# A change to a kernel

A Trainium2 kernel in Tile. Each change is traced through the code before it is run; then its result is given, and at the end why.

## The inputs

From the reference program:

~~~python
D_MODEL = 1024
BATCH = 1
SEQ = 256
DEPTH = 2
CTX_LEN = 256
GRID_W = 64
HEAD_DIM = 64
N_HEADS = 8
N_KV_HEADS = 2
GQA = N_HEADS // N_KV_HEADS
ATTN_WIDTH = N_HEADS * HEAD_DIM
KV_WIDTH = N_KV_HEADS * HEAD_DIM
WINDOW = 128
ATTN_BLOCK = 128
ATTN_SCALE = HEAD_DIM ** -0.5
ROPE_BASE = 10000.0
CONV_WIDTH = D_MODEL // 4
GM_WIDTH = D_MODEL // 4
GM_GROUPS = 4
GM_HEAD = GM_WIDTH // GM_GROUPS
CHUNK = 128
MIX_WIDTH = ATTN_WIDTH + CONV_WIDTH + GM_WIDTH
IN_WIDTH = ATTN_WIDTH + 2 * KV_WIDTH + 3 * CONV_WIDTH + 2 * GM_WIDTH
SPLIT_POINTS = (ATTN_WIDTH,
                ATTN_WIDTH + KV_WIDTH,
                ATTN_WIDTH + 2 * KV_WIDTH,
                ATTN_WIDTH + 2 * KV_WIDTH + CONV_WIDTH,
                ATTN_WIDTH + 2 * KV_WIDTH + 2 * CONV_WIDTH,
                ATTN_WIDTH + 2 * KV_WIDTH + 3 * CONV_WIDTH,
                ATTN_WIDTH + 2 * KV_WIDTH + 3 * CONV_WIDTH + GM_WIDTH)
N_GROUPS = 4
EXP_PER_GROUP = 8
TOP_K = 2
MOE_BLOCK = 128
def setup_inputs(seed=0):
    out = dict(first_inputs(seed))
    for name, value in second_inputs(seed + 1).items():
        if name != "x":
            out[name + "_2"] = value
    return out
def setup_inputs(seed=0):
    import zlib
    import numpy as np
    out = dict(_drawn_inputs(seed))
    spreads = {}
    factors = {'attn_sink': 8.0,
     'gm_bs': 5.396,
     'b_rg': 6.98,
     'b_re': 3.906,
     'swa_sinks_2': 8.0,
     'ssm_norm_w_2': 3.565,
     'norm_xq_w_2': 8.0,
     'norm_mem_w_2': 8.0}
    for name, (base, spread) in spreads.items():
        noise = np.random.default_rng([zlib.crc32(name.encode()), seed]).standard_normal(out[name].shape)
        drawn = base * np.exp(spread * noise) if base else spread * noise
        out[name] = __import__('jax').numpy.asarray(drawn.astype(out[name].dtype))
    for name, factor in factors.items():
        out[name] = (out[name] * factor).astype(out[name].dtype)
    return out
~~~

## The kernel

This version passes the check below. Parts that the changes do not touch are left out, as marked.

~~~python
import math
from collections import deque
from contextlib import ExitStack
from functools import partial
import numpy as np
import concourse.bass as bass
import concourse.tile as tile
from concourse import mybir
from concourse.bass import ds
import concourse._compat as _compat
def _warn_once_fixed(msg, *args, **kwargs):
    pass
# ... lines 13 to 24 left out
D = 1024
# ... lines 26 to 37 left out
def make_plan(caps, order):
    lists = {"b": [], "m": [], "s": []}
    p = 0
    while p < len(caps):
# ... lines 42 to 45 left out
        else:
            n = P // c
            assert caps[p:p + n] == [c] * n
            lists["m" if c == 64 else "s"].append((c, list(range(p, p + n)), 0))
            p += n
    groups, blocks, stages = [], [], []
    for i, pat in enumerate(order):
        ids = list(range(len(groups), len(groups) + len(pat)))
        groups += [lists[ch].pop(0) for ch in pat]
        blocks.append(ids)
        seq = [(z, g) for z in "ABC" for g in ids]
        if i == 0:
            a, b = ids
            seq = [("A", a), ("B", a), ("A", b), ("C", a), ("B", b), ("C", b)]
        stages += [(i, z, g) for z, g in seq]
    assert not any(lists.values())
    return groups, blocks, stages
def constants():
    f = np.float32
    i = np.arange(P)
    out = {}
    ident = np.eye(P, dtype=f)
    tri = np.concatenate([(i[:, None] <= i[None, :]).astype(f), np.ones((P, 384), f)], 1)
    mA = np.where(i[None, :] > i[:, None], f(NEG), f(0))
    mB = np.where(i[None, :] < i[:, None], f(NEG), f(0))
    mC = np.where(i[None, :] <= i[:, None], f(NEG), f(0))
    sel2 = np.zeros((P, 2), f)
    for j in range(4):
        sel2[32 * j, 0] = 1
        sel2[32 * j + 1, 1] = 1
    iota = np.tile(np.arange(256, dtype=f), (P, 1))
    rcol = np.stack([i, i % 64, i % 32, i + 128], 1).astype(f)
    w4 = np.tile(np.array([4, 3, 2, 1], f), (P, 1))
    w8 = np.tile(np.arange(8, 0, -1).astype(f), (P, 1))
    col = np.stack([31 - i + np.where(i < NSTATIC, 1 << 20, 0), i], 1).astype(f)
    cap4 = np.tile(np.array(CAPS[4], f), (P, 1))
    cap2 = np.tile(np.array(CAPS[2], f), (P, 1))
    out["cst_a"] = np.concatenate([ident, sel2, iota, rcol, w4, w8, col, cap4, cap2], 1)
    out["cst_m"] = np.concatenate([mA, mB, mC, tri], 1)
    def rot(half):
        r = np.zeros((P, P), f)
        for k in range(P):
            if k % (2 * half) < half:
                r[k, k + half] = -1
            else:
                r[k, k - half] = 1
        return r.T.copy()
    dup = [np.zeros((P, P), f) for _ in range(2)]
    for q in range(2):
        for m in range(P):
            dup[q][64 * q + m % 64, m] = 1
    freqs = (np.float32(10000.0) ** (-np.arange(16, dtype=f) / f(16))).astype(f)
    t = np.arange(S)
    row, colp = (t // 64).astype(f), (t % 64).astype(f)
    ang = np.zeros((P, S), f)
    for d in range(P):
        pos = row if d % 64 < 32 else colp
        ang[d] = pos * freqs[d % 16]
    out["cst_1"] = np.concatenate([rot(16), dup[0], dup[1], np.cos(ang), np.sin(ang)], 1)
    inv = (f(1.0) / (f(10000.0) ** (np.arange(0, 64, 2, dtype=f) / f(64)))).astype(f)
    ang2 = np.zeros((P, S), f)
    for d in range(P):
        ang2[d] = t.astype(f) * inv[d % 32]
    out["cst_2"] = np.concatenate([rot(32), dup[0], dup[1], np.cos(ang2), np.sin(ang2)], 1)
    return {k: np.ascontiguousarray(v, dtype=f) for k, v in out.items()}
def row_b(ap, n):
    return bass.AP(tensor=ap.tensor, offset=ap.offset, ap=[[0, P], [1, n]])
class Stream:
    UNIT = 2048
    def __init__(self, nc):
        self.nc = nc
        self.free = {}
        self.q, self.ready, self.n = deque(), deque(), 0
# ... lines 119 to 124 stand in the diff
        self.q.append((fn, level))
        self.pump()
    def pump(self):
        while self.q:
            fn, level = self.q[0]
            lv = [i for i in range(level, -1, -1) if self.free.get(i)]
            if not lv:
                return
            self.q.popleft()
            slot = self.free[lv[0]].popleft()
            t = slot[0].tile([P, self.UNIT], F32, name=f"wu{self.n}", tag=slot[1], bufs=1)
            self.n += 1
            fn(t)
            self.ready.append((t, slot))
    def get(self):
        assert self.ready, "stream empty"
# ... lines 141 to 147 stand in the diff
        for k0 in range(0, ks, per):
            kk = min(per, ks - k0)
            def fn(t, k0=k0, kk=kk):
                with queue or ExitStack():
                    i = (self.nc.gpsimd if queue else self.nc.sync).dma_start(
                        t[:, :kk * n].rearrange("p (k f) -> p k f", k=kk),
                        src[k0 * P:(k0 + kk) * P].rearrange("(k p) f -> p k f", p=P)).ins
                if not queue:
                    self.last = i
            self.push(fn, level)
    def push_ex(self, src, reg, k0, per, n):
        def fn(t):
            r = reg()
            self.last = self.nc.sync.dma_start(
                t[:, :per * n].rearrange("p (k f) -> p k f", k=per),
                src[ds(r, 1), k0 * P:(k0 + per) * P, :].rearrange("o (k p) f -> p (o k) f", p=P)).ins
        self.push(fn, 2)
    def get_kn(self, ks, n):
        per = self.UNIT // n
        units, views = [], []
        for k0 in range(0, ks, per):
            u = self.get()
            units.append(u)
            for k in range(min(per, ks - k0)):
                views.append(u[0][:, k * n:(k + 1) * n])
        return views, units
class Pair:
    def __init__(self, hi, lo):
        self.hi, self.lo = hi, lo
    def __getitem__(self, ix):
# ... lines 178 to 183 stand in the diff
        self.uid = 0
        self.modT, self.bada, self.plans = {}, {}, {}
    def rpool(self, name):
        return self.tc.tile_pool(name=name, bufs=1, side="right")
    def nm(self, s):
        self.uid += 1
        return f"{s}_{self.uid}"
    def ev(self, out, in_, scale=None, bias=None, eng=None):
        nc = self.nc
        n = in_.free_size()
        if eng is None:
            eng = "act" if self.ld["act"] <= self.ld["dve"] else "dve"
        self.ld[eng] += n + 150
        if eng == "act":
            if scale is None and bias is None:
                nc.scalar.copy(out, in_)
            else:
                nc.scalar.activation(out, in_, AF.Identity, scale=1.0 if scale is None else scale,
                                     bias=0.0 if bias is None else bias)
        else:
            if scale is None and bias is None:
                nc.vector.tensor_copy(out, in_)
            elif bias is None:
                nc.vector.tensor_scalar(out, in_, scale, None, op0=OP.mult)
            else:
                nc.vector.tensor_scalar(out, in_, scale, bias, op0=OP.mult, op1=OP.add)
    def pt(self, tag="mm", shape=None, dt=F32):
        return self.ps.tile(shape or [P, 512], dt, name=self.nm("ps" + tag), tag=tag,
                            bufs={"mm": 4, "t": 2, "s": 2}[tag])
    def mm(self, out, lhsT, rhs, start, stop):
        return self.nc.tensor.matmul(out, lhsT, rhs, start=start, stop=stop).ins
    def mm3(self, out, lhsT, rhs, start, stop):
        self.mm(out, lhsT.hi, rhs.hi, start, False)
        self.mm(out, lhsT.hi, rhs.lo, False, False)
        return self.mm(out, lhsT.lo, rhs.hi, False, stop)
    def pair(self, pool, shape, name, bufs=1):
        return Pair(*(pool.tile(shape, F32R, name=self.nm(name + z), tag=name + z, bufs=bufs) for z in "hl"))
    def split(self, out, src, eng="dve", hi_eng="act"):
        if hi_eng == "act":
            self.nc.scalar.copy(out.hi, src)
        else:
            self.nc.vector.tensor_copy(out.hi, src)
        e = self.nc.vector if eng == "dve" else self.nc.gpsimd
        e.tensor_tensor(out.lo, src, out.hi.bitcast(F32), op=OP.subtract)
        self.ld["act" if hi_eng == "act" else "dve"] += src.free_size() + 150
        if eng == "dve":
            self.ld["dve"] += src.free_size() + 150
    def get_split(self, n=256):
        ws = self.ws
        u = ws.get()
        if self.wsp:
            p = self.pair(self.wsp, [P, ws.UNIT], "wsplit", bufs=2)
        else:
            p = Pair(*(self.wb.tile([P, ws.UNIT], F32R, name=self.nm("wsplit"), tag=f"ws1_{self.wbi + z}", bufs=1)
                       for z in range(2)))
            self.wbi = 2 - self.wbi
        self.split(p, u[0], eng="dve")
        ws.done([u])
        return [p[:, k * n:(k + 1) * n] for k in range(ws.UNIT // n)]
    def tr(self, out, in_):
        n = in_.shape[0]
        self.nc.tensor.transpose(out, in_, self.ident[0:n, 0:n])
    def setup(self, es):
        nc, tc = self.nc, self.tc
        a = self.a
        cp = es.enter_context(tc.tile_pool(name="const", bufs=1))
        self.cp = cp
        crow = cp.tile([16, P], F32, name="crow")
        nc.sync.dma_start(crow[0:8, :], a["c"].rearrange("o (k p) -> (o k) p", p=P))
        nc.sync.dma_start(crow[8:16, :], a["c_ctx"].rearrange("(k p) -> k p", p=P))
        ca = cp.tile([P, a["cst_a"].shape[1]], F32, name="cst_a_sb")
# ... lines 255 to 279 left out
        with self.rpool("cst_tmp") as tp:
# ... lines 281 to 301 left out
    def ln_norm(self, pool, mv):
# ... lines 303 to 307 left out
        nb = pool.tile([P, 1], F32, name=self.nm("nb"), tag="nb", bufs=4)
        nc.vector.tensor_scalar(nb, mv[:, 0:1], rs, -1.0, op0=OP.mult, op1=OP.mult)
        return rs, nb
# ... lines 311 to 319 left out
    def push_cols(self, w, c0, c1, level=0):
        for c in range(c0, c1, 256):
            self.ws.push_kn(w[:, c:c + 256], KD, 256, level)
    def push_ada(self, l, n0, n1, level=0):
        for n in range(n0, n1):
            self.ws.push_kn(self.a["w_ada"][l][:, n * 512:(n + 1) * 512], KD, 512, level)
# ... lines 326 to 332 left out
    def ada_chunk(self, l, n, pool):
        nc = self.nc
        ps = self.pt("mm")
        w, units = self.ws.get_kn(KD, 512)
# ... lines 337 to 339 left out
        self.ws.done(units)
# ... lines 341 to 404 left out
    def softmax_pair(self, pool, sps, nk, scale, sink, P_out):
# ... lines 406 to 412 left out
        if sink is not None:
# ... lines 414 to 416 left out
            es = sm("es")
            nc.vector.tensor_tensor(es, sink, m, op=OP.subtract)
            nc.scalar.activation(es, es, AF.Exp)
# ... lines 420 to 429 left out
        if sink is not None:
            nc.vector.tensor_tensor(den, den, es, op=OP.add)
# ... lines 432 to 434 left out
    def gqa_attention(self, pool, qT, kdup, v, q0, keys, masks, sinkB, scale, out, gate=None, more=None):
# ... lines 436 to 441 left out
        for kv in range(2):
            PT = pool.tile([P, nk, 2, 2, P], F32, name=self.nm("PT"), tag="PT", bufs=1)
            for cc in range(2):
                c = 2 * kv + cc
                sps = []
                for par in range(2):
# ... lines 448 to 451 left out
                    sps.append(ps)
# ... lines 453 to 459 left out
                self.softmax_pair(pool, sps, nk * P, scale, None if sinkB is None else sinkB[:, 2 * c:2 * c + 2],
# ... lines 461 to 475 left out
        if gate is None:
# ... lines 477 to 481 left out
    def block1_layer(self, l, acc, hT, fill, after):
        nc, tc, a = self.nc, self.tc, self.a
        last = l == 1
        NT = 2 if last else 4
        N = NT * P
        es = ExitStack()
        e2 = ExitStack()
        mp = e2.enter_context(tc.tile_pool(name=f"mix{l}", bufs=1))
        mixT = mp.tile([P, KD, N], F32, name=f"mixT{l}")
        pq = nc.scalar if last else nc.sync
        wr = mp.tile([P, KD, 36], F32, name=f"wr{l}")
        pq.dma_start(wr[:, :, 0:4], a["w_rg"][l].rearrange("(k p) f -> p k f", p=P))
        pq.dma_start(wr[:, :, 4:36], a["w_re"][l].rearrange("(k p) f -> p k f", p=P))
        br = mp.tile([P, 36], F32, name=f"br{l}")
        pq.dma_start(br[:, 0:4], row_b(a["b_rg"][l], 4))
        pq.dma_start(br[:, 4:36], row_b(a["b_re"][l], 32))
        lgc, lbc = (self.rows_to_cols(mp, a[n][l].rearrange("(k p) -> k p", p=P), KD, n, pq)
                    for n in ("ln1_g", "ln1_b"))
        self.dense_in(l, last, NT, hT, fill, mixT)
        if l == 0:
            self.wb, self.wbi = self.wb_es.enter_context(self.rpool("wb")), 0
            self.ws.add(1, self.wb, self.SLOTS[1])
        else:
            self.hT1_es.close()
        mid = None
        if last:
            self.km = self.s2_es.enter_context(self.rpool("km"))
# ... lines 509 to 515 left out
        lp = es.enter_context(self.rpool(f"lp{l}"))
        logits = lp.tile([P, NT, 36], F32, name=f"logits{l}")
        tok = self.pair(es.enter_context(self.rpool(f"tokp{l}")), [P, NT, D], f"tok{l}")
        G2 = lp.tile([P, 1 if last else 2, D], F32, name=f"G2_{l}")
        def slots2():
            self.ws.add(2, es.enter_context(self.rpool(f"wc{l}")), self.SLOTS[2][l])
# ... lines 522 to 524 left out
        self.dense_out(l, last, NT, acc, mixT, wr, br, lgc, lbc, logits, tok, G2, mid)
        e2.close()
        if last:
            self.sp2 = self.s2_es.enter_context(tc.tile_pool(name="b2s", bufs=1))
        else:
            slots2()
        self.moe(l, NT, lp, tok, logits, acc, G2)
        self.ws.drop(2)
        es.close()
        after()
    def dense_in(self, l, last, NT, hT, fill, mixT):
# ... lines 536 to 538 left out
        with ExitStack() as es:
            dp = es.enter_context(self.rpool(f"din{l}"))
# ... lines 541 to 545 left out
            if hT is None:
                pre = []
                self.wsp = es.enter_context(tc.tile_pool(name=f"wsp{l}", bufs=1))
# ... lines 549 to 553 left out
            with self.rpool(f"att{l}") as ap_:
# ... lines 555 to 611 left out
                for c in range(2):
                    cc = dp.tile([P, N], F32, name=self.nm("cc"), tag="cc" if c else "cc0", bufs=1)
                    self.ev(cc, self.fm(w, c, hT, 0, N))
                    ccs.append(cc)
# ... lines 616 to 665 left out
    def push_dense(self, l, level):
# ... lines 667 to 675 left out
        self.ws.push_kn(self.a["w_out"][l][:, 0:512], KD, 512, level)
    def dense_out(self, l, last, NT, acc, mixT, wr, br, lgc, lbc, logits, tok, G2, mid):
# ... lines 678 to 681 left out
        with tc.tile_pool(name=f"dout{l}", bufs=1) as dp:
# ... lines 683 to 721 left out
            def g2():
# ... lines 723 to 725 left out
                self.bcast(dp, [G2[:, w_, :] for w_ in range(nw)], cols2.rearrange("p w k -> p (w k)"))
            for h in range(2):
                wo, units = self.ws.get_kn(KD, 512)
                c = slice(h * 512, (h + 1) * 512)
                for t in range(NT):
# ... lines 731 to 733 left out
                    r = acc[t][:, c]
# ... lines 735 to 743 left out
                    pl = self.pt("s")
                    for k in range(4):
                        last_mm = self.mm(pl[:, :36], zT[:, k, :], wrA[:, who[t], 4 * h + k, :], k == 0, k == 3)
                    self.pe_marks = [last_mm] * 4
                    if h == 0:
                        nc.vector.tensor_copy(logits[:, t, :], pl[:, :36])
                    if h:
                        self.dense_out_tail(l, t, dp, acc, sts[t], A[:, who[t], :], B[:, who[t], :], lin[:, :, who[t], :],
                                            lg, lb, pl, logits, tok, t == NT - 1)
                        if t == NT - 1:
                            self.ws.done(units)
                        for ll, n in self.ADA_OUT[l][1 + t]:
                            self.ada_chunk(ll, n, dp)
                if h == 0:
                    self.ws.done(units)
# ... lines 759 to 767 left out
    def dense_out_tail(self, l, t, dp, acc, st, A, B, lin, lg, lb, pl, logits, tok, end):
        nc = self.nc
        z = acc[t]
        mv = dp.tile([P, 2], F32, name=self.nm("bnmv"), tag="bnmv", bufs=4)
        nc.vector.bn_aggr(mv, st)
        rs, nb = self.ln_norm(dp, mv)
        o = logits[:, t, :]
        nc.vector.tensor_tensor(o, o, pl[:, :36], op=OP.add)
        sh = dp.tile([P, 36], F32, name=self.nm("lsh"), tag="lsh", bufs=2)
        nc.vector.scalar_tensor_tensor(sh, lin[:, 0, :], nb, lin[:, 1, :], op0=OP.mult, op1=OP.add)
        nc.vector.scalar_tensor_tensor(o, o, rs, sh, op0=OP.mult, op1=OP.add)
        nc.scalar.activation(z, z, AF.Identity, scale=rs, bias=nb)
        hx = dp.tile([P, D], F32, name=self.nm("hx"), tag="hx", bufs=2)
        for h in range(2):
# ... lines 782 to 785 left out
            self.split(tok[:, t, c], hx[:, c])
        nc.gpsimd.tensor_tensor(z, z, lg, op=OP.mult)
        nc.gpsimd.tensor_tensor(z, z, lb, op=OP.add)
    def route(self, pool, lg, NT, M, gate):
        nc = self.nc
        n = [0]
        def tl(*shape):
            n[0] += 1
            return pool.tile([P] + list(shape), F32, name=self.nm("rt"), tag=f"rt{n[0]}", bufs=1)
# ... lines 795 to 809 left out
        es = tl(NT, 4, 8)
        nc.vector.tensor_tensor(es, lg[:, :, 4:36].rearrange("p t (g e) -> p t g e", g=4),
                                ohg[:, :, :, None].to_broadcast([P, NT, 4, 8]), op=OP.mult)
        el = tl(NT, 8)
        nc.vector.reduce_sum(el, es.rearrange("p t g e -> p t e g"), axis=AX.X)
# ... lines 815 to 843 left out
    def plan(self, pool, rp, NT, M, gate):
# ... lines 845 to 847 left out
        def tl(shape, name, dt=F32, p=rp):
            return p.tile(shape, dt, name=self.nm(name))
# ... lines 850 to 913 left out
    def units(self, NT, stages, groups, reg):
        for l, _, z, g in stages:
            w, ps_, base = groups[g]
            if base:
                continue
            src, ks, n = {"A": ("w1", 8, 512), "B": ("w3", 8, 512), "C": ("w2", 4, 1024)}[z]
            per = Stream.UNIT // n
            for k0 in range(0, ks, per):
                for p in ps_:
                    self.ws.push_ex(self.a[src][l], reg(p), k0, per, n)
    def static_units(self, l, NT):
        for h in range(2):
            if h:
                self.ws.push_kn(self.a["w_out"][l][:, 512:D], KD, 512, 1)
            for chunks in self.ADA_OUT[l][h:] if h else self.ADA_OUT[l][:1]:
                for ll, n in chunks:
                    self.push_ada(ll, n, n + 1, 1)
        for ll, n in self.ADA_RT[l]:
            self.push_ada(ll, n, n + 1, 1)
        if not l:
            self.static_experts(l, NT)
    def static_experts(self, l, NT):
        if l:
            for c in range(0, D, 256):
                self.ws.push_kn(self.a["w_mk_2"][0][:, c:c + 256], KD, 256, 1, self.tc.issue_after(self.bc_last))
        groups, blocks, stages = self.plans[NT] = make_plan(CAPS[NT], ORDER[NT])
        n = 0
        while all(p < NSTATIC for p in groups[stages[n][2]][1]):
            n += 1
        self.nstatic = n
        self.units(NT, [(l, *x) for x in stages[:n]], groups, lambda p: lambda: p)
    def moe(self, l, NT, lp, tok, logits, acc, G2):
        nc, tc, a = self.nc, self.tc, self.a
        groups, blocks, stages = self.plans[NT]
        with (self.rpool if NT == 2 else lambda n: tc.tile_pool(name=n, bufs=1))(f"rt{l}") as rp:
            M = rp.tile([P, NT, NE], F32, name=f"M{l}")
            gate = rp.tile([P, NT, NE], F32, name=f"gate{l}")
            for ll, n in self.ADA_RT[l]:
                self.ada_chunk(ll, n, rp)
            gates = self.route(rp, logits, NT, M, gate)
            gates()
            pl = self.plan(lp, rp, NT, M, gate)
        idx = pl["idx"]
        regs = {}
        def reg(p):
            def get():
                if p not in regs:
                    regs[p] = nc.sync.value_load(idx[0:1, p:p + 1], min_val=0, max_val=NE - 1)
                return regs[p]
            return get
        self.units(NT, [(l, *x) for x in stages[self.nstatic:]], groups, reg)
        self.after_experts(l)
        if l:
            self.k0 = self.km.tile([P, KD, S], F32, name="mkT0", tag="K0", bufs=1)
            self.k0w = [self.ws.get_kn(KD, 256) for u in range(4)]
            self.mem_k0(self.mT, self.k0, [0, 1])
        self.moe_main(l, NT, pl, tok, acc, G2)
    def affine(self, tp):
        nc, a = self.nc, self.a
        mod = self.modT[1]
        A, B = self.aff = [self.cp.tile([P, KD, 2], F32, name=f"aff_{z}") for z in "ab"]
        lg, lb = (self.rows_to_cols(tp, a[n][0].rearrange("(k p) -> k p", p=P), KD, n) for n in ("ln2_g", "ln2_b"))
        nc.vector.tensor_tensor(A, mod[:, 1], lg[:, :, None].to_broadcast([P, KD, 2]), op=OP.mult)
        nc.vector.tensor_tensor(B, mod[:, 1], lb[:, :, None].to_broadcast([P, KD, 2]), op=OP.mult)
        nc.vector.tensor_tensor(B, B, mod[:, 0], op=OP.add)
    def after_experts(self, l):
        if l == 0:
            self.push_ada(1, 6, 8, 1)
            self.push_dense(1, 1)
        else:
            for i in range(2):
                self.push_block2(i)
    def moe_main(self, l, NT, pl, tok, acc, G2):
        nc, tc = self.nc, self.tc
# ... lines 988 to 995 stand in the diff
                n = len(gb) * P
                G = T([P, NT, 512], "G", 1, F32R)
                pgate = self.pt("s")
                for i, (w, ps_, base) in enumerate(gb):
                    nj, p0 = len(ps_), ps_[0]
                    nc.vector.tensor_tensor(
                        G[:, :, i * P:(i + 1) * P].rearrange("p t (j w) -> p t j w", j=nj),
                        self.iota[:, base:base + w][:, None, None, :].to_broadcast([P, NT, nj, w]),
                        pl["pos"][:, :, p0:p0 + nj][:, :, :, None].to_broadcast([P, NT, nj, w]),
                        op=OP.is_equal)
                Gf = G.bitcast(F32)
                xq = []
                def step(q):
                    xt = T([P, 2, 512], "xT", 4)
                    for kk in range(2):
                        k = 2 * q + kk
                        ps = self.pt("t")
                        for t in range(NT):
                            for z, src in enumerate((tok.hi, tok.lo)):
                                self.mm(ps[:, :n], src[:, t, k * P:(k + 1) * P], G[:, t, :n],
                                        t == 0 and z == 0, t == NT - 1 and z == 1)
                        self.ev(xt[:, kk, :n], ps[:, :n])
                    xq.append(xt)
                def gates():
                    for i, (w, ps_, base) in enumerate(gb):
                        for t in range(NT):
                            for j, p in enumerate(ps_):
                                self.mm(pgate[w * j:w * (j + 1), i:i + 1],
                                        Gf[:, t, i * P + w * j:i * P + w * (j + 1)], pl["gs"][:, t, p:p + 1],
                                        t == 0, t == NT - 1)
                    gcol = T([P, 4], "gcol", 2)
                    nc.vector.tensor_copy(gcol[:, :len(gb)], pgate[:, :len(gb)])
                    return gcol
                return dict(xq=xq, step=step, gates=gates)
            def scatter(g, yh, yl, end=None):
                w, ps_, base = groups[g]
                nj, p0 = len(ps_), ps_[0]
                sel = T([32, nj, w], "sel", 2, F32R)
                nc.gpsimd.tensor_copy(sel, self.ident[0:32, p0:p0 + nj][:, :, None].to_broadcast([32, nj, w]))
                pp = self.pt("s")
                self.mm(pp[:, :N], sel.rearrange("p j w -> p (j w)"), pl["posS"], True, True)
                Sm = T([P, N], "S", 1, F32R)
                ci = {128: 0, 64: 1, 32: 2}[w] if not base else 3
                nc.vector.tensor_scalar(Sm, pp[:, :N], self.rcol[:, ci:ci + 1], None, op0=OP.is_equal)
                for t in range(NT):
                    for h in range(2):
                        c = slice(h * 512, (h + 1) * 512)
                        ps = self.pt("mm")
                        self.mm(ps, Sm[:, t * P:(t + 1) * P], yh[h], True, False)
                        self.mm(ps, Sm[:, t * P:(t + 1) * P], yl[h], False, True)
                        y = T([P, 512], "yg", 3 if NT == 4 else 2)
                        nc.vector.tensor_tensor(y, ps, G2[:, who[t], c], op=OP.mult)
                        e = nc.gpsimd if h or not end else nc.vector
                        e.tensor_tensor(acc[t][:, c], acc[t][:, c], y, op=OP.add)
                    if end and t % 2:
                        end(t - 1)
                        end(t)
            W, sil, hTs = {}, {}, {}
            shared = [g + 1 < len(groups) and groups[g + 1][1] == groups[g][1] for g in range(len(groups))]
            def get(z, g, kh):
                w, ps_, base = groups[g]
                if not base:
                    W[z, ps_[0], kh] = [self.ws.get() for _ in ps_]
                return W[z, ps_[0], kh]
            def release(z, g, kh):
                if not shared[g]:
                    self.ws.done(W.pop((z, groups[g][1][0], kh)))
            cur = prep(0)
            for q in range(4):
                cur["step"](q)
# ... lines 1066 to 1073 stand in the diff
                nj = len(ps_)
                i = blocks[b].index(g)
                s0 = i * P
                if b != nb:
                    for q in range(len(nxt["xq"]), 4):
                        nxt["step"](q)
                    gcol = nxt["gates"]()
                    cur, nb = nxt, b
                if z in "AB":
                    ps = self.pt("mm")
                    for k in range(KD):
                        if k % 4 == 0:
                            u = get(z, g, k // 4)
                        for j in range(nj):
                            self.mm(ps[w * j:w * (j + 1), :], cur["xq"][k // 2][:, k % 2, s0 + w * j:s0 + w * (j + 1)],
                                    u[j][0][:, (k % 4) * 512:(k % 4 + 1) * 512], k == 0, k == KD - 1)
                        if k % 4 == 3:
                            release(z, g, k // 4)
                    if z == "A":
                        sil[g] = T([P, 512], "sil", 5)
                        nc.scalar.activation(sil[g], ps, AF.Silu)
                    else:
                        nc.vector.tensor_tensor(sil[g], sil[g], ps, op=OP.mult)
# ... lines 1097 to 1103 stand in the diff
                            self.params2_load(self.sp2)
                        if self.small:
                            with tc.issue_after(self.ws.last):
                                for _ in range(min(4, len(self.small))):
                                    self.small.popleft()()
# ... lines 1109 to 1114 stand in the diff
                    self.tr(tp[:, f * P:(f + 1) * P], h_[:, f * P:(f + 1) * P])
                hT = T([P, 4, P], "hT", 2)
                self.ev(hT.rearrange("p f s -> p (f s)"), tp)
                if not any(zz == "B" and bb == b for bb, zz, _ in stages[si:]) and b + 1 < len(blocks):
                    if not any(zz == "C" and bb == b and not any(z3 == "B" and b3 == b for b3, z3, _ in stages[x:])
                               for x, (bb, zz, _) in enumerate(stages[:si])):
                        nxt = prep(b + 1)
                    if len(nxt["xq"]) < 4:
                        nxt["step"](len(nxt["xq"]))
                yps = [self.pt("mm"), self.pt("mm")]
                for k in range(4):
                    if k % 2 == 0:
                        u = get(z, g, k // 2)
                    for h in range(2):
                        for j in range(nj):
                            self.mm(yps[h][w * j:w * (j + 1), :], hT[:, k, w * j:w * (j + 1)],
                                    u[j][0][:, (k % 2) * 1024 + h * 512:(k % 2) * 1024 + (h + 1) * 512],
                                    k == 0, k == 3)
                    if k % 2 == 1:
                        release(z, g, k // 2)
                if late is not None:
                    scatter(*late)
                yh, yl = [], []
                gc = gcol[:, i:i + 1]
                for h in range(2):
                    a_ = T([P, 512], f"yh{h}", 1, F32R)
                    nc.scalar.activation(a_, yps[h], AF.Copy, scale=gc)
                    b_ = T([P, 512], f"yl{h}", 1, F32R)
                    nc.vector.scalar_tensor_tensor(b_, yps[h], gc, a_.bitcast(F32), op0=OP.mult, op1=OP.subtract)
                    yh.append(a_)
                    yl.append(b_)
                late = (g, yh, yl)
            scatter(*late, end=lambda t: self.ln_z(mp, acc[t]))
    def fallback(self, l, NT, pl, tok, acc, G2, T):
        nc, tc, a = self.nc, self.tc, self.a
        n = NT * NE
        fv = nc.values_load(pl["flag"][0:1, 0:1], min_val=0, max_val=1)
        with tc.If(fv > 0):
            sm = T([P, 512], "yg", 3 if NT == 4 else 2)
            v3 = lambda i: sm[:, i * n:(i + 1) * n].rearrange("p (t e) -> p t e", t=NT)
            ov, oe, ove = (v3(i) for i in range(3))
            cur, col, g = sm[:, 3 * n:3 * n + 1], sm[:, 3 * n + 32:3 * n + 64], sm[:, 3 * n + 64:3 * n + 64 + NT]
            nc.vector.tensor_tensor(ov, pl["pos"], self.cap[NT][:, None, :].to_broadcast([P, NT, NE]), op=OP.is_ge)
            nc.vector.tensor_tensor(ov, ov, pl["gs"], op=OP.mult)
            ovT = T([P, NT * P], "S", 1)
            ps = self.pt("mm")
            for t in range(NT):
                self.tr(ps[0:32, t * P:(t + 1) * P], ov[:, t, :])
            nc.vector.tensor_copy(ovT[0:32, :], ps[0:32, :NT * P])
            ps = self.pt("s")
            for t in range(NT):
                self.mm(ps[:, t * 32:(t + 1) * 32], ovT[0:32, t * P:(t + 1) * P], pl["permT"], True, True)
            nc.vector.tensor_copy(sm[:, 2 * n:3 * n], ps[:, :n])
            nc.vector.memset(cur, 0.0)
            with tc.For_i(0, NE, 1) as e:
                nc.vector.tensor_scalar(col, self.iota[:, 0:NE], cur, None, op0=OP.is_equal)
                nc.vector.tensor_tensor(oe, ove, col[:, None, :].to_broadcast([P, NT, NE]), op=OP.mult)
                nc.vector.reduce_sum(g, oe, axis=AX.X)
                nc.vector.tensor_scalar(cur, cur, 1.0, None, op0=OP.add)
                def product(src, k, c, lhs, ps, first, last):
                    w = T([P, 512], "hT", 2)
                    nc.sync.dma_start(w, a[src][l][ds(e, 1), k * P:(k + 1) * P, c].rearrange("o p f -> p (o f)"))
                    for t in range(NT):
                        tp = self.pt("t")
                        self.tr(tp[:, 0:P], lhs(t))
                        xT = T([P, 512], "yh0", 1)[:, 0:P]
                        nc.scalar.copy(xT, tp[:, 0:P])
                        self.mm(ps[t], xT, w, first, last)
                hs = []
                for src in ("w1", "w3"):
                    ps = [self.pt("mm") for t in range(NT)]
                    for k in range(KD):
                        def rows(t):
                            c = slice(k * P, (k + 1) * P)
                            hx = T([P, 512], "yl0", 1)[:, 0:P]
                            nc.vector.tensor_tensor(hx, tok.hi.bitcast(F32)[:, t, c], tok.lo.bitcast(F32)[:, t, c], op=OP.add)
                            return hx
                        product(src, k, slice(0, 512), rows, ps, k == 0, k == KD - 1)
                    for t in range(NT):
                        if src == "w1":
                            hs.append(T([P, 512], "sil", 5))
# ... lines 1196 to 1198 left out
                for h in range(2):
# ... lines 1200 to 1203 left out
                    for t in range(NT):
                        o = acc[t][:, c]
                        y = T([P, 512], "yl1", 1)
                        nc.vector.tensor_tensor(y, ps[t], G2[:, (0, 0, 1, 1)[t], c], op=OP.mult)
                        nc.vector.scalar_tensor_tensor(o, y, g[:, t:t + 1], o, op0=OP.mult, op1=OP.add)
    def ln_z(self, pool, r):
        rs, nb = self.ln_stats(pool, r)
        self.nc.scalar.activation(r, r, AF.Identity, scale=rs, bias=nb)
    def ln2(self, l, acc):
        nc, tc, a = self.nc, self.tc, self.a
        with tc.tile_pool(name=f"ln2_{l}", bufs=1) as dp:
# ... lines 1215 to 1219 left out
            for t in range(2):
                e.tensor_tensor(acc[t], acc[t], lg, op=OP.mult)
                e.tensor_tensor(acc[t], acc[t], lb, op=OP.add)
    def square_sum(self, pool, x, out):
        n = x.shape[1]
        j = pool.tile([P, n], F32, name=self.nm("sqj"), tag=f"sqj{n}", bufs=1)
        self.nc.scalar.activation(j, x, AF.Square, accum_out=out)
    def rms_recip(self, pool, ss):
        nc = self.nc
        if ss.shape[1] > 1:
# ... lines 1230 to 1237 left out
    def norm_T(self, hT, xs, ssq, wcol):
        nc = self.nc
        with self.rpool(self.nm("ntmp")) as tp:
            dg = []
            for t in range(2):
# ... lines 1243 to 1245 left out
                dg.append(d)
# ... lines 1247 to 1279 left out
    def mem_T(self, l, mT, pool=None, wcol=None):
        nc, a = self.nc, self.a
        with ExitStack() as es:
            xp = pool or es.enter_context(self.rpool(f"memx{l}"))
# ... lines 1284 to 1288 left out
            else:
                with self.tc.issue_after(self.ws.last):
                    for t in range(2):
                        x = xp.tile([P, D], F32, name=self.nm("memx"))
                        nc.sync.dma_start(x, a["mem_2"][0, t * P:(t + 1) * P, :])
                        xs.append(x)
            for x in xs:
# ... lines 1296 to 1298 left out
                ssq.append(q)
            self.norm_T(mT, xs, ssq, self.prm[l]["nmw"] if wcol is None else wcol)
    def mem_k0(self, mT, mkT, us):
        for u in us:
            w, units = self.k0w[u]
            with self.tc.issue_after(self.pe_marks[u]) if u in [0, 1] else ExitStack():
# ... lines 1305 to 1309 left out
            self.ws.done(units)
    def mem_v0(self, mT, mv):
        for u in range(4):
            w, units = self.ws.get_kn(KD, 256)
# ... lines 1314 to 1318 left out
            self.ws.done(units)
# ... lines 1320 to 1329 left out
    def log1p_exp_neg_abs(self, pool, x, shape):
        nc = self.nc
        T = lambda n: pool.tile(shape, F32, name=self.nm(n), tag=n, bufs=1)
        e, w, ln, mk = T("lpe"), T("lpw"), T("lpl"), T("lpm")
# ... lines 1334 to 1345 left out
    def params2_load(self, sp):
        nc, a = self.nc, self.a
        self.small = deque()
        load = lambda o, i: self.small.append(lambda: nc.sync.dma_start(o, i))
# ... lines 1350 to 1352 left out
        for l in range(2):
# ... lines 1354 to 1356 left out
            for k, n in (("wmix", "norm_mix_w_2"), ("wxq", "norm_xq_w_2"), ("wssm", "ssm_norm_w_2"),
                         ("nmw", "norm_mem_w_2"), ("cw", "conv_w_2"), ("cbias", "conv_b_2")):
                src = a[n][l].rearrange("t (c p) -> (t c) p" if k == "cw" else "(k p) -> k p", p=P)
                m = src.shape[0]
# ... lines 1361 to 1378 left out
            self.prm.append(r)
# ... lines 1380 to 1410 left out
    def gates2(self, l, hT, dp):
# ... lines 1412 to 1427 left out
        b3 = lambda x: x[:, :, None, :].to_broadcast([P, 2, 3, x.shape[2]])
# ... lines 1429 to 1462 left out
    def block2_layer(self, l, xs, ssq, start):
        nc, tc = self.nc, self.tc
        r = self.prm[l]
        with ExitStack() as es:
            ma = es.enter_context(self.rpool(f"b2m{l}"))
            mixA = self.pair(ma, [P, 8, S], f"mixA{l}")
            with ExitStack() as e2:
                dp = e2.enter_context(self.rpool(f"b2d{l}"))
                eh, e3 = ExitStack(), ExitStack()
                hT = self.pair(eh.enter_context(self.rpool(f"b2h{l}")), [P, KD, S], "h2T")
# ... lines 1473 to 1476 left out
                fx = eh.enter_context(self.rpool(f"fox{l}"))
                with tc.tile_pool(name=f"swa{l}", bufs=1) as sp:
# ... lines 1479 to 1483 left out
                sp = e3.enter_context(tc.tile_pool(name=f"ssm{l}", bufs=1))
                zg, xT, more = self.ssm_proj(l, hT, sp)
# ... lines 1486 to 1488 left out
                eh.close()
                rb = dp.tile([P, 2], F32, name=f"rb{l}")
                self.ssm(l, zg, xT, gates, e2, e3, xs, mixA, rb)
                e3.close()
                em = ExitStack()
                mp = em.enter_context(tc.tile_pool(name=f"ma{l}", bufs=1))
                hT = self.pair(mp, [P, KD, S], "hqT")
                dp = e2.enter_context(self.rpool(f"b2o{l}"))
# ... lines 1497 to 1504 left out
        with em:
            self.mem_attention(l, xs, ssq, mp, hT)
# ... lines 1507 to 1541 left out
    def fox_proj(self, l, hT, dp):
# ... lines 1543 to 1555 left out
        parts = [partial(fm, u, lambda i, ps, dst=dst: self.ev(dst[:, i, :], ps)) for dst in (qT, kT) for u in range(2)]
        parts += [partial(tm, u) for u in range(2)]
        parts += [partial(fm, u, lambda i, ps: nc.scalar.activation(sg[:, i, :], ps, AF.Silu)) for u in range(2)]
        return (qT, kT, v, sg), deque(parts)
    def fox_attention(self, l, fo, c3, dp, mixT, more):
# ... lines 1561 to 1563 left out
        for qb in range(2):
# ... lines 1565 to 1567 left out
            for c in range(4):
                sps = []
                for par in range(2):
# ... lines 1571 to 1573 left out
                    sps.append(ps)
# ... lines 1575 to 1594 left out
    def ssm_proj(self, l, hT, dp):
# ... lines 1596 to 1598 left out
        xT = dp.tile([P, 12, S], F32, name=f"xT{l}")
# ... lines 1600 to 1603 left out
        def conv(u):
            w = self.get_split()
            for j in range(2):
# ... lines 1607 to 1616 left out
                nc.scalar.activation(xT[:, i, :], y, AF.Silu)
        return zg, xT, deque([partial(gate, u) for u in range(4)] + [partial(conv, u) for u in range(6)])
    def ssm(self, l, zg, xT, gates, es, e3, xs, mixA, rb):
# ... lines 1620 to 1622 left out
        mixB = self.mixB = self.pair(es.enter_context(self.rpool(f"mixB{l}")), [P, 8, S], f"mixB{l}")
        dp = e3.enter_context(self.rpool(f"ssc{l}"))
        xd = dp.tile([P, 2, D], F32, name=f"xd{l}")
        for t in range(2):
            for h in range(2):
                ps = self.pt("t")
                for k in range(4):
                    self.tr(ps[:, k * P:(k + 1) * P], xT[:, 4 * h + k, t * P:(t + 1) * P])
# ... lines 1631 to 1635 left out
        for g in range(2):
            self.tr(ps[:, g * P:(g + 1) * P], xT[:, 8 + g, 0:P])
# ... lines 1638 to 1640 left out
        for g in range(2):
# ... lines 1642 to 1644 left out
            xd2.append(x)
        cbT = dp.tile([P, 2, 2, P], F32, name=f"cbT{l}")
        ps = self.pt("t")
        for t in range(2):
            for g in range(2):
                o = (2 * t + g) * P
                self.mm(ps[:, o:o + P], xT[:, 8 + g, t * P:(t + 1) * P], xT[:, 10 + g, t * P:(t + 1) * P], True, True)
# ... lines 1652 to 1658 left out
        def decay(c):
# ... lines 1660 to 1666 left out
            M = dp.tile([P, 2, 2, P], F32, name=self.nm("dM"), tag="dM", bufs=3)
# ... lines 1668 to 1675 left out
        for c in range(8):
# ... lines 1677 to 1689 left out
            self.mm(pe[:, P:2 * P], stt[:, g, (c % 4) * P:(c % 4 + 1) * P], xT[:, 10 + g, P:S], True, True)
# ... lines 1691 to 1694 left out
            nc.vector.scalar_tensor_tensor(y, xT[:, c, :], dsk[:, c:c + 1], py[:, 0:S], op0=OP.mult, op1=OP.add)
# ... lines 1696 to 1713 left out
    def mem_attention(self, l, xs, ssq, dp, hT):
        nc = self.nc
        mkT, mv = self.kv[l]
        with ExitStack() as es:
            more = lambda h: None
            if l == 0:
                kp = es.enter_context(self.tc.tile_pool(name="mem1", bufs=1))
# ... lines 1721 to 1760 left out
            if l == 0:
                v1 = self.kp.tile([P, 2, D], F32, name="mv1", tag="mv", bufs=1)
                self.kv.append((k1, v1))
# ... lines 1764 to 1776 left out
    def block2(self, xs, out):
        nc, a, tc = self.nc, self.a, self.tc
        with ExitStack() as es:
            self.kp = es.enter_context(self.rpool("kv"))
# ... lines 1781 to 1783 left out
            with self.rpool("sq0") as qp:
# ... lines 1785 to 1790 left out
            with self.rpool("fin") as fp:
# ... lines 1792 to 1800 left out
def body(tc, a, stop=None):
    nc = tc.nc
    k = Kern(tc, a)
    with ExitStack() as es:
        k.dr = es.enter_context(tc.tile_pool(name="dr", bufs=1, space=DRAM))
        k.ps = es.enter_context(tc.tile_pool(name="ps", bufs=1, space=PSUM))
        wp = es.enter_context(tc.tile_pool(name="wp", bufs=1))
        k.ws = Stream(nc)
        k.wb_es, k.hT1_es = ExitStack(), ExitStack()
        k.s2_es = es.enter_context(ExitStack())
        k.setup(es)
        k.ws.add(0, wp, k.SLOTS[0])
        k.push_ada(0, 0, 4)
        xp = es.enter_context(tc.tile_pool(name="xp", bufs=1))
        acc = [xp.tile([P, D], F32, name=f"xs{t}") for t in range(2)]
        ec = ExitStack()
        cp = ec.enter_context(tc.tile_pool(name="xc", bufs=1))
        acc += [cp.tile([P, D], F32, name=f"cs{t}") for t in range(2)]
        for i, n in enumerate(("x", "x", "ctx", "ctx")):
            nc.sync.dma_start(acc[i], a[n][0, (i % 2) * P:(i % 2 + 1) * P, :])
        k.push_dense(0, 0)
        def fill0(hT, pre):
            with k.rpool("xin") as xp:
                raw = xp.tile([P, KD, 512], F32, name="xraw")
                for n in range(4):
                    k.ada_chunk(0, n, xp)
                    if n == 3:
                        pre.append(k.get_split())
                    if n < 2:
                        k.raw_T(raw, acc[2 * n:2 * n + 2], n)
# ... lines 1831 to 1835 left out
        def after0():
            p = k.hT1_es.enter_context(k.rpool("hT1p"))
            hT = nxt["hT"] = k.pair(p, [P, KD, 512], "hT1")
            k.wsp = k.hT1_es.enter_context(k.rpool("wsp1"))
            with tc.tile_pool(name="aff", bufs=1) as tp:
                nxt["pre"] = []
                for c in range(2):
                    k.transposed_mod(tp, hT, acc[2 * c:2 * c + 2], *k.aff, c)
                    k.ada_chunk(1, 6 + c, tp)
                nxt["pre"] = [k.get_split() for i in range(2)]
            k.ln2(0, acc)
        k.block1_layer(0, acc, None, fill0, after0)
        ec.close()
        if stop == "l0":
            for t in range(2):
                nc.sync.dma_start(a["out"][t * P:(t + 1) * P, :], acc[t])
            return
        k.block1_layer(1, acc[:2], nxt["hT"], nxt["pre"], lambda: k.ln2(1, acc))
        k.ws.drop(1)
        if stop == "l1":
            k.s2_es.close()
            for t in range(2):
                nc.sync.dma_start(a["out"][t * P:(t + 1) * P, :], acc[t])
            return
        k.block2(acc[:2], a["out"])
        k.s2_es.close()
        k.wb_es.close()
# ... lines 1863 to 1867 left out
def kernel(**inputs):
# ... lines 1869 to 1874 left out
    for name, v in host.items():
        arrays[f"in_{name}_dram"] = v
        aps[name] = nc.dram_tensor(f"in_{name}_dram", v.shape, mybir.dt.from_np(v.dtype), kind="ExternalInput").ap()
# ... lines 1878 to 1882 left out
~~~

## The check

Each version is built for the chip and then run in the instruction-level simulator with its race detector on. The run must end, and the outputs must be finite and agree with the reference within bounds. A version can fail by a data race, a semaphore race, a deadlock, NaN or inf, wrong values, a read of memory that it has not written, or a refusal by the build. The simulator fills memory that was never written with NaN and refuses most reads of bytes that still belong to an earlier tile. Tile gives a tile its slot at its first write; tiles of one tag take their slots in the order in which the code first writes them, while other ready work may be reordered; a deadlock over slots is found when the kernel is built.

## Change 1, to the kernel above

~~~diff
--- before.py
+++ after.py
@@ -119,6 +119,9 @@
     def add(self, level, pool, slots):
         self.free[level] = deque((pool, f"ws{level}_{i}", level) for i in range(slots))
         self.pump()
+    def extra(self, pool, slots):
+        self.free[2].extend((pool, f"wsx_{i}", None) for i in range(slots))
+        self.pump()
     def drop(self, level):
         del self.free[level]
     def push(self, fn, level):
@@ -141,7 +144,8 @@
         return self.ready.popleft()
     def done(self, units):
         for _, slot in units:
-            self.free[slot[2]].append(slot)
+            if slot[2] is not None:
+                self.free[slot[2]].append(slot)
         self.pump()
     def push_kn(self, src, ks, n, level=0, queue=None):
         per = self.UNIT // n
@@ -178,6 +182,7 @@
         return Pair(self.hi[ix], self.lo[ix])
 class Kern:
     SLOTS = (4, 4, {0: 2, 1: 3})
+    EXTRA = 2
     def __init__(self, tc, a):
         self.tc, self.nc, self.a = tc, tc.nc, a
         self.ld = {"act": 0.0, "dve": 0.0}
@@ -988,8 +993,11 @@
         N = NT * P
         groups, blocks, stages = self.plans[NT]
         who = (0, 0, 1, 1)[:NT]
-        with tc.tile_pool(name=f"moeb{l}", bufs=1) as mp, tc.tile_pool(name=f"moe{l}", bufs=1) as mp0:
-            T = lambda shape, tag, bufs, dt=F32: (mp0 if tag in ("xT", "G", "gcol") else mp).tile(
+        with ExitStack() as es, tc.tile_pool(name=f"moe{l}", bufs=1) as mp0:
+            ex = ExitStack()
+            self.ws.extra(ex.enter_context(self.rpool(f"wx{l}")), self.EXTRA)
+            mp = None
+            T = lambda shape, tag, bufs, dt=F32: (mp0 if tag in ("xT", "G", "gcol", "sil", "hT") else mp).tile(
                 shape, dt, name=self.nm(tag), tag=tag, bufs=bufs)
             def prep(b):
                 gb = [groups[g] for g in blocks[b]]
@@ -1066,8 +1074,8 @@
             gcol = cur["gates"]()
             if l:
                 self.mem_k0(self.mT, self.k0, [2, 3])
-            self.fallback(l, NT, pl, tok, acc, G2, T)
             late = None
+            fallback = partial(self.fallback, l, NT, pl, tok, acc, G2, T)
             nb = 0
             for si, (b, z, g) in enumerate(stages):
                 w, ps_, base = groups[g]
@@ -1097,7 +1105,10 @@
                     if late is not None:
                         scatter(*late)
                         late = None
-                    if l == 0 and si == 4:
+                        if b and fallback:
+                            fallback()
+                            fallback = None
+                    if l == 0 and si == 7:
                         self.affine(mp)
                     if l:
                         if si == 0:
@@ -1109,6 +1120,9 @@
                             if not self.small:
                                 self.block2_prepare()
                     continue
+                if mp is None:
+                    ex.close()
+                    mp = es.enter_context(self.rpool(f"moeb{l}"))
                 h_ = sil.pop(g)
                 tp = self.pt("t")
                 for f in range(4):
~~~

### Trace

1. The hunks in order.
 - `Stream.extra` appends slots `(pool, "wsx_i", None)` to `free[2]` and pumps.
 - `done` does not return a slot whose level is `None`.
 - `EXTRA = 2`: two units of 2048 fp32, 8 KiB per partition each.
 - `moe_main` opens right-side pool `wx{l}`, sets `mp = None`, and moves tags `sil` and `hT` to `mp0`.
 - `fallback` becomes a `partial`, called once after a scatter when `b` is nonzero.
 - `affine(mp)` moves from stage 4 to stage 7.
 - At the first C stage `ex.close()` runs and `moeb{l}` opens on the right.

2. Is `mp` used while it is `None`? `prep(0)` asks for `G`, `xT` and `gcol`; stages A and B ask for `sil`; all are in `mp0`. Tags `sel`, `S`, `yg`, `yh*`, `yl*` come from `scatter`, the C tail and `fallback`. `late` is first set at the end of a C stage, after `if mp is None:`. The lambda reads `mp` when called, so it sees the assigned pool. This closes.

3. Does `affine` still run, with a pool? `if l == 0 and si == 7` sits at the indentation of `if z == "A":`, inside `if z in "AB":`, so it runs for A or B. Block 0 fills si 0 to 5 (A a, B a, A b, C a, B b, C b). Block 1 starts with A at 6; with one group si 7 is B, with more it is A. Either way the call is reached if block 1 exists, and `mp` exists from si 3. `self.aff` is read in `after0`, after the layer's `moe`. This closes.

4. Which units take the extra slots in layer 0? `SLOTS = (4, 4, {0: 2, 1: 3})` gives 10 ordinary slots. The `ADA_RT` units have been consumed, and expert units are pushed at level 2, which may use every level. The ready queue then holds expert units 0 to 9, if more than ten are queued, and `free[2]` is empty. `extra` pumps at once: units 10 and 11 go into `wsx_0` and `wsx_1`. The level 1 pushes of `after_experts` lie behind the expert units in FIFO order.

5. In layer 1 there are 11 slots. `k0w` got four units; `mem_k0(..., [0, 1])` returned two, so two are still held and ready holds expert units 0 to 8. The extras take units 9 and 10. `mem_k0(..., [2, 3])` then returns its two ordinary slots, which take units 11 and 12.

6. Are those extra units consumed before `ex.close()`? Unit reads go through `get`, which pops in order. Each A or B stage needs two half-K steps of `nj` units, so 2·nj units; a group with `base` needs none.
 Before si 3 the consumed count is 2·nj(a) + 2·nj(b) + 2·nj(a). With two 64-row groups it is 4 + 4 + 4 = 12, exactly units 0 to 11. With a 128-row group followed by a 32-row group it is 2 + 2 + 8 = 12. Two 128-row groups give only 6, and units 10 and 11 would be read after their pool closed. `CAPS`, `ORDER` and `NSTATIC` are in the left-out lines.

7. What do the printed lines say about those constants? They leave block 0's group widths open. The 12-unit need of a 64/64 pair equals the 10 slots plus `EXTRA = 2` in layer 0, and covers the 11 needed in layer 1. The constant therefore fits that reading, but the printed lines do not prove it. This stays the chief open risk.

8. If the extras are consumed, are the bytes reused safely? The last readers of `wsx_*` are the PE matmuls of A b. `moeb` tiles are first written by later instructions, and the release of a tile depends on all its accessors. No `wsx` tile depends on a `moeb` tile, so no cycle forms. `done` drops the slot, so no later `push` can make a tile from the closed pool. The remaining circulation is the original 10 or 11 slots, so `assert self.ready` meets no fewer units than before.

9. Pool order. `wx` is opened on the right and closed before `moeb` opens on the right. `prep` and `step` open no pool. In layer 1, `params2_load(self.sp2)` gets an existing pool. `small` is drained four per A or B stage, so at most 12 are gone before si 3. Two layers with six named loads each, plus left-out ones, suggest that `block2_prepare` comes no earlier than the third drain; its body is left out. At exit `mp0` (left) closes before `moeb` (right), on separate sides. Nothing printed breaks the order.

10. Space. The early `wx` is 16 KiB. The `moeb` named tags for NT = 4 are S 2, sel 1, yg 6, yh and yl 8: 17 KiB, plus small norm and `affine` tiles. For NT = 2 they are 1 + 1 + 4 + 8 = 14 KiB, so the early right side grows by about 2 KiB in layer 1. `sil` and `hT` (10 + 4 KiB) only change pool. The total cannot be formed because the other pools are partly left out.

11. Does the delayed `fallback` starve for slots? It is reached at the first A stage of block 1, after the scatter of C b. One `sil` tile is live there, and `hs` takes up to four for NT = 4: 1 + 4 = 5, equal to `bufs` 5. `yh0`, `yl0` and `yl1` have been read by the scatter just issued. The A stage's `ps` has been read by the Silu, so four `mm` banks can come free; `pgate` was copied to `gcol`, and `prep(2)` has not run. `hT` from C b is already read by its matmuls. Slots suffice.

12. Are the values of the delayed `fallback` the same? It adds its product to `acc[t]`, and the scatters also only add to it. `ln_z` runs in the final scatter, after it. `tok`, `pl` and `G2` are not rewritten in the loop. With at least two blocks it runs exactly once. Only the order of fp32 additions changes. This closes.

13. Operand legality. `wx` units are SBUF fp32 tiles of the same `[P, 2048]` shape, written by the same sync-queue DMAs and read by PE. Moved tags keep dtype and shape. No GpSimd operand moves to PSUM, and no new PSUM tag appears.

14. Weighing. The riskiest new access is the PE read of units 10 and 11 out of `wsx_*` against `ex.close()` at the first C. The line that closes it is `W[z, ps_[0], kh] = [self.ws.get() for _ in ps_]`, run for 12 units before si 3, provided block 0 is wide enough. If it is not, units 10 and 11 would be read after their pool closed. The second risk is the small growth in layer 1. Everything else closes, and the count of 12 matching 10 + 2 makes a pass the likelier forecast.

Verdict before the run: it passes the check (chance of passing: 64 in 100).

### Result

The version passed the check.

## Why change 1 passed

A near version deadlocked:

~~~text
DeadlockException: Deadlock detected!
Tile G_888_4034 (needed by I-4036, InstTensorTensor from kernel.py::1009) is waiting for a slot of tag 'G' of pool 'moe0' (bufs=1); all of that tag's slots are held by G_516_2817.
Tile sel_936_4289 (needed by I-4290, InstTensorCopy from kernel.py::1042) is waiting for a slot of tag 'sel' of pool 'moeb0' (bufs=2); all of that tag's slots are held by sel_851_3807, sel_906_4173.
Tile yl0_537_2993 (needed by I-2952, BassTileConditionalBlock from kernel.py::1164) is waiting for a slot of tag 'yl0' of pool 'moeb0' (bufs=1); all of that tag's slots are held by yl0_524_2932.
[cut]
~~~

From that version to this one:

~~~diff
--- before.py
+++ after.py
@@ -1076,4 +1076,5 @@
                 self.mem_k0(self.mT, self.k0, [2, 3])
             late = None
+            fallback = partial(self.fallback, l, NT, pl, tok, acc, G2, T)
             nb = 0
             for si, (b, z, g) in enumerate(stages):
@@ -1083,6 +1084,4 @@
                 s0 = i * P
                 if b != nb:
-                    if not nb:
-                        self.fallback(l, NT, pl, tok, acc, G2, T)
                     for q in range(len(nxt["xq"]), 4):
                         nxt["step"](q)
@@ -1107,4 +1106,7 @@
                         scatter(*late)
                         late = None
+                        if b and fallback:
+                            fallback()
+                            fallback = None
                     if l == 0 and si == 7:
                         self.affine(mp)
~~~

The easiest place to break was the one-slot `yl0` (and likewise `yh0`, `yl1`) shared by a C stage and `fallback`. C writes `b_ = T([P, 512], f"yl{h}", 1, F32R)` and leaves it in `late`; only a later `scatter(*late)` reads it. `fallback` requests `hx = T([P, 512], "yl0", 1)`. By the slot rule in the message, a tile waits while its tag's slots are all held.

The near version called `fallback` under `if b != nb:`, before that scatter. Its report has `yl0_537_2993`, needed by a `BassTileConditionalBlock`, waiting for `yl0_524_2932`. The holder is likely C b's `late`, whose reader the code places behind the conditional. The `G` and `sel` waits are likely downstream.

Here `scatter(*late)` and `late = None` precede `if b and fallback:`, so the readers that free the slot come first. At stage 4 the scatter of C a also runs, but `b` is 0. At stage 6 it runs for C b, then `fallback`.

The kernel before the change called `fallback` before the stage loop, when no `late` existed. That place is closed now, because `mp` is `None` until the first C. The rule comes from the message, the order from the code. The simulator pass settles nothing about the chip.

The trace in hindsight. The forecast was right. Step 11 decided it: "`yh0`, `yl0` and `yl1` have been read by the scatter just issued" is the line whose absence deadlocked the near version. Step 14 nevertheless ranked the `wsx` units as riskiest.

Step 10 is false in "the early right side grows by about 2 KiB in layer 1": `moeb` stood on the default side before, so the right side gains `wx`'s 16 KiB early; about 2 KiB is the net change of both sides, 16 less 14.

Steps 6 and 7 rested on left-out `CAPS`, `ORDER` and `NSTATIC`, and step 9 on the left-out `block2_prepare`. The pass settles for the simulated run that the extra units, the pool order and the space work; it does not print the group widths.

To carry over. When a call that allocates from one-slot tags is moved into a pipelined loop, check for each shared tag that the held tile's last reader stands before the call in the code; here the deferred `late` scatter had to come before `fallback`.
